# A change to a kernel

A Trainium2 kernel in Tile for eight cores. Each change is traced through the code before it is run; then its result is given, and at the end why.

## The inputs

From the reference program:

~~~python
D_MODEL = 1024
BATCH = 1
SEQ = 512
DEPTH = 2
N_HEADS_A = 8
D_COMP_A = 32
D_V_A = 2 * D_COMP_A
WIDTH_A = N_HEADS_A * D_V_A
ROPE_DIMS = D_COMP_A // 4
ROPE_THETA = 500000.0
Q_BLOCK = 128
WIDTH_B = 512
CONV_WIDTH = 31
N_GROUPS_C = 4
GROUP_C = 128
WIDTH_C = N_GROUPS_C * GROUP_C
N_BRANCH = 3
IN_WIDTH = 3 * WIDTH_A + 2 * WIDTH_B + WIDTH_C
D_FF = -(-8 * D_MODEL // (3 * 256)) * 256
EPS = 1e-6
kernel_name = 'hybrid_diffattn_conformer_fnet_gated'
_drawn_inputs = setup_float32
def setup_float32(seed: int = 0) -> dict:
    key = jax.random.key(0)
    ks = jax.random.split(key, 24)
    f32 = jnp.float32
    L, D = DEPTH, D_MODEL
    def nrm(k, shape, scale):
        return jax.random.normal(k, shape, f32) * scale
    return {
        'x': nrm(ks[0], (BATCH, SEQ, D), 1.0),
        'norm1_g': 1.0 + nrm(ks[1], (L, D), 0.02),
        'w_in': nrm(ks[2], (L, D, IN_WIDTH), D ** -0.5),
        'qnorm_g': 1.0 + nrm(ks[3], (L, D_COMP_A), 0.02),
        'knorm_g': 1.0 + nrm(ks[4], (L, D_COMP_A), 0.02),
        'lambda_q1': nrm(ks[5], (L, D_COMP_A), 0.1),
        'lambda_k1': nrm(ks[6], (L, D_COMP_A), 0.1),
        'lambda_q2': nrm(ks[7], (L, D_COMP_A), 0.1),
        'lambda_k2': nrm(ks[8], (L, D_COMP_A), 0.1),
        'subln_g': 1.0 + nrm(ks[9], (L, D_V_A), 0.02),
        'w_proj_a': nrm(ks[10], (L, WIDTH_A, D), WIDTH_A ** -0.5),
        'conv_w': nrm(ks[11], (L, CONV_WIDTH, WIDTH_B), CONV_WIDTH ** -0.5),
        'conv_b': nrm(ks[12], (L, WIDTH_B), 0.02),
        'conv_ln_g': 1.0 + nrm(ks[13], (L, WIDTH_B), 0.02),
        'conv_ln_b': nrm(ks[14], (L, WIDTH_B), 0.02),
        'w_proj_b': nrm(ks[15], (L, WIDTH_B, D), WIDTH_B ** -0.5),
        'w_proj_c': nrm(ks[16], (L, WIDTH_C, D), WIDTH_C ** -0.5),
        'w_gate': nrm(ks[17], (L, D, N_BRANCH * D), D ** -0.5),
        'b_gate': nrm(ks[18], (L, N_BRANCH * D), 0.02),
        'w_out': nrm(ks[19], (L, D, D), D ** -0.5),
        'norm2_g': 1.0 + nrm(ks[20], (L, D), 0.02),
        'w_ffn_in': nrm(ks[21], (L, D, 2 * D_FF), D ** -0.5),
        'w_ffn_out': nrm(ks[22], (L, D_FF, D), D_FF ** -0.5),
    }
def setup_float32(seed=0):
    import zlib
    import numpy as np
    out = dict(_drawn_inputs(seed))
    spreads = {}
    factors = {'qnorm_g': 4.694,
     'knorm_g': 6.361,
     'lambda_k2': 3.086,
     'subln_g': 4.676,
     'conv_b': 3.154,
     'conv_ln_g': 5.307,
     'conv_ln_b': 5.81,
     'b_gate': 8.0,
     'norm2_g': 3.223}
    for name, (base, spread) in spreads.items():
        noise = np.random.default_rng([zlib.crc32(name.encode()), seed]).standard_normal(out[name].shape)
        drawn = base * np.exp(spread * noise) if base else spread * noise
        out[name] = __import__('jax').numpy.asarray(drawn.astype(out[name].dtype))
    for name, factor in factors.items():
        out[name] = (out[name] * factor).astype(out[name].dtype)
    return out
def setup_inputs():
    return {k: jnp.asarray(v).astype(jnp.bfloat16) for k, v in setup_float32(0).items()}
~~~

## The kernel

This version passes the check below. Parts that the changes do not touch are left out, as marked.

~~~python
import math
import numpy as np
import ml_dtypes
import concourse.bass as bass
from concourse import mybir
AF = mybir.ActivationFunctionType
ALU = mybir.AluOpType
AX = mybir.AxisListType
BF = mybir.dt.bfloat16
F32 = mybir.dt.float32
I32 = mybir.dt.int32
EPS = 1e-6
E = mybir.EngineType
S = 512
NC_ = 2
T = S // NC_
# ... lines 17 to 43 left out
def kernel(tc, ins, outs):
# ... lines 45 to 53 left out
    with tc.sbuf_pool(name="w", bufs=1) as wp, tc.sbuf_pool(name="wk", bufs=2) as wk, tc.sbuf_pool(name="w1", bufs=1) as w1, \
# ... lines 55 to 57 left out
        def mm_t(shape, dt=F32):
            return pmm.tile(shape, dt, name="mm", tag="mm")
# ... lines 60 to 75 left out
        with tc.collective(replica_groups=G8, shared_outs=[t[:] for t in {id(t): t for t in rb.values()}.values()], sems=NSEM) as cc:
# ... lines 77 to 174 left out
            def run(g, n=10 ** 6):
                for _ in range(n):
                    if next(g, None) is None:
                        break
            def later(n, g):
                for _ in range(n):
                    yield 1
                yield from g
            def steps(g, n):
                for _ in range(n):
                    if next(g, None) is None:
                        return
                    yield 1
# ... lines 188 to 190 left out
            def par(*gens):
                gens = list(gens)
                while gens:
                    gens = [g for g in gens if next(g, None) is not None]
# ... lines 195 to 225 left out
            def busy(ps, n):
                N = ps.shape[-1]
                for _ in range(n):
                    PE.matmul(ps, wz[:, 0:128], wz[:, 0:N], start=True, stop=True)
            psd = mm_t([128, 512])
            busy(psd[:], 8)
# ... lines 232 to 276 left out
            def small_params():
                psm = sm_t([128, 32], BF)
                PE.transpose(psm[:], sm[:], ident[0:32, 0:32])
                V.tensor_copy(smT[:], psm[:])
                V.tensor_scalar(smh[:], psm[:], 0.5, None, op0=ALU.mult)
                V.tensor_copy(smT[0:64, 17:23], smT[64:128, 17:23])
                V.tensor_copy(smh[0:64, 17:23], smh[64:128, 17:23])
# ... lines 284 to 291 left out
            def tap_diag(l):
# ... lines 293 to 295 left out
                dgw.append(d)
            def lam_params():
                prow = mm_t([128, 384])
# ... lines 299 to 326 left out
            rbc = [rbc0[:, c * T:(c + 1) * T] for c in range(NC_)]
            xown = [xo[c][:] for c in range(NC_)]
            def qk_in(l, c):
                w, X = W[l], xq[c]
                P1 = mm_t([128, NB, 128])
# ... lines 332 to 389 left out
            def tk(c, qk3):
                for t_, dstT in ((1, kT), (0, qT)):
                    pk = at_t([128, 2, T], BF)
                    for j in range(2):
                        for b in range(NB):
                            PE.transpose(pk[0:96, j, b * 128:(b + 1) * 128], qk3[:, b, 2 * t_ + j, :], ident)
                    if t_:
                        V.tensor_copy(dstT[0:96, :, c * T:(c + 1) * T], pk[0:96])
                    else:
                        A.activation(dstT[0:96, :, c * T:(c + 1) * T], pk[0:96], AF.Copy)
            def v_in(l, c):
                w, X = W[l], xin[c]
                Pv = mm_t([128, NB, 64])
                for b in range(NB):
                    for k in range(8):
                        PE.matmul(Pv[:, b, :], X[:, k, b * 128:(b + 1) * 128], w["win"][:, k, 128:192], start=(k == 0), stop=(k == 7))
                return Pv
            def v_post(c, Pv):
                V.tensor_tensor(vt[:, c * NB:(c + 1) * NB, 0:64], Pv[:], rsc[c].unsqueeze(2).to_broadcast([128, NB, 64]), op=ALU.mult)
            def glu_pe(l, c):
                w, X = W[l], xin[c]
                P3 = mm_t([128, T])
                for k in range(8):
                    PE.matmul(P3[:], w["win"][:, k, 192:320], X[:, k, :], start=(k == 0), stop=(k == 7))
                return P3
            def glu_a(c, P3):
                sg = wk.tile([128, T], F32, name="glu_s")
                V.tensor_tensor(sg[:], P3[:], rbc[c], op=ALU.mult)
                th = wk.tile([64, T], F32, name="glu_t")
                A.activation(th[:], sg[64:128, :], AF.Tanh, scale=0.5)
                return sg, th
            def glu_b(c, sg, th):
                V.scalar_tensor_tensor(gpad[0:64, 15 + c * T:15 + (c + 1) * T], th[:], 1.0, sg[0:64, :], op0=ALU.add, op1=ALU.mult)
                A.activation(gpad[64:128, 14 + c * T:14 + (c + 1) * T], gpad[0:64, 15 + c * T:15 + (c + 1) * T], AF.Copy)
            def four_in(l, c):
                four_act(c, four_pe(l, c))
            def four_pe(l, c):
                w, X = W[l], xin[c]
                P2 = mm_t([128, NB, 128])
                for b in range(NB):
                    for k in range(8):
                        PE.matmul(P2[:, b, :], X[:, k, b * 128:(b + 1) * 128], w["win"][:, k, 320:448], start=(k == 0), stop=(k == 7))
                return P2
            def four_act(c, P2):
                rs, b0 = rsc[c], c * NB
                for b in range(NB):
                    A.activation(ft[:, b0 + b, :], P2[:, b, :], AF.Copy, scale=rs[:, b:b + 1])
            def conv(l, cvs):
                P4 = mm_t([128, T])
                busy(P4[:], 3)
                for j in range(16):
                    for c in range(2):
                        PE.matmul(P4[64 * c:64 * c + 64, :], dgw[l][:, j, :], gpad[:, 2 * j + c * T:2 * j + (c + 1) * T], start=(j == 0), stop=(j == 15))
                    yield 1
                cv = w1.tile([128, T], F32, name="cv")
                cvb = w1.tile([128, T], BF, name="cvb")
                cq = w1.tile([128, T], BF, name="cq")
                cbias = smT[:, 17 + l:18 + l]
                A.activation(cvb[:], P4[:], AF.Identity, bias=cbias)
                A.activation(cq[:], P4[:], AF.Square, bias=cbias)
                A.activation(cv[:], P4[:], AF.Identity, bias=cbias)
                cvs.append((cv, cvb, cq))
            def conv_stat(l, cvb, cq):
                pst = sm_t([128, NB, 2, 2])
                for b in range(NB):
                    f = slice(b * 128, b * 128 + 128)
                    PE.matmul(pst[:, b, 0, :], cvb[:, f], hsel, start=True, stop=True)
                    PE.matmul(pst[:, b, 1, :], cq[:, f], hsel, start=True, stop=True)
                cst = wk.tile([128, 8], F32, name="cst")
                li_ = V.tensor_scalar(cst[:].rearrange("p (c b t) -> p c b t", c=2, b=NB), pst[:].rearrange("p b t c -> p c b t"), 1.0 / 512, None, op0=ALU.mult)
                xchg(rb["cs", l][:], cst[:], repeat="R p f -> S p R f")
                held[:] = [li_]
                load_wfi(l)
                load_wfo(l)
            def fourier(l):
                P5 = mm_t([128, 512])
# ... lines 466 to 471 left out
                P6 = mm_t([128, 256])
# ... lines 473 to 498 left out
            def ln_apply(l, cv):
                ps = sm_t([128, 2, T])
                busy(ps[:].rearrange("p a f -> p (a f)"), 1)
                for i in range(2):
                    for b in range(4):
                        spread(ps[64 * (b // 2):64 * (b // 2) + 64, i, (b % 2) * 128:(b % 2) * 128 + 128], lnh, 4 * i + b, 64)
                yield 1
                yn = w1.tile([128, T], F32, name="yn")
                V.tensor_tensor(yn[:], cv[:], ps[:, 0, :], op=ALU.mult)
                yield 1
                V.tensor_tensor(yn[:], yn[:], ps[:, 1, :], op=ALU.subtract)
                yield 1
                V.tensor_scalar(yn[:], yn[:], smh[:, 19 + l:20 + l], smh[:, 21 + l:22 + l], op0=ALU.mult, op1=ALU.add)
                yt = w1.tile([128, T], F32, name="yt")
                A.activation(yt[:], yn[:], AF.Tanh)
                yield 1
                for c in range(NC_):
                    p = slice(64 * c, 64 * c + 64)
                    V.scalar_tensor_tensor(pay_ab[c][64:128, :], yt[p, :], 1.0, yn[p, :], op0=ALU.add, op1=ALU.mult)
                    yield 1
            def attn_s(c, b, mx, pool):
                for j in range(2):
                    pS = pool([128, 512])
                    PE.matmul(pS[:], qT[0:96, j, (c * NB + b) * 128:(c * NB + b + 1) * 128], kT[0:96, j, :], start=True, stop=True)
                    V.tensor_reduce(mx[:, j, b:b + 1], pS[:], axis=AX.X, op=ALU.max)
# ... lines 524 to 529 left out
            def attn_sx(ps, mx, b):
                for j in range(2):
                    V.tensor_reduce(mx[:, j, b:b + 1], ps[j][:], axis=AX.X, op=ALU.max)
            def attn_x(c, mx):
                V.tensor_scalar(mxt[c][:, :, 0], mx[:].rearrange("p j b -> p (j b)"), -1.0, None, op0=ALU.mult)
# ... lines 535 to 585 left out
            def attn_out(l, c, ab_):
                pa = (sm_t if c else at_t)([128, T], BF)
                for b in range(NB):
                    PE.transpose(pa[0:64, b * 128:(b + 1) * 128], ab_[:, b, :], ident)
                V.tensor_copy(pay_ab[c][0:64, :], pa[0:64, :])
            def send_ab(l, c):
                xchg(rb["ab", l, c][:], pay_ab[c][:], repeat="R p f -> S p R f")
            def po_t(shape):
                return ppo.tile(shape, F32, name="po", tag="po")
            def gzs(l, gs, P7):
                for g, p in zip(gs, P7):
                    gate_post(l, *g, p)
                    yield 1
            def gate_pe(l, c, br, pool=None):
                P7 = (pool or at_t)([128, T])
                for k in range(8):
                    PE.matmul(P7[:], W[l]["wg"][:, k, br * 128:(br + 1) * 128], xin[c][:, k, :], start=(k == 0), stop=(k == 7))
                return P7
            def gate_post(l, c, br, P7):
                gz = wk.tile([128, T], F32, name="gz")
                V.tensor_tensor(gz[:], P7[:], rbc[c], op=ALU.mult)
                A.activation(gts[c][:, br, :], gz[:], AF.Tanh, scale=0.5, bias=smh[:, 11 + 3 * l + br:12 + 3 * l + br])
            def gz(l, c, P7, br0=0):
                for i in range(len(P7)):
                    gate_post(l, c, br0 + i, P7[i])
                    yield 1
                    yield 1
            def proj_c(l, c):
                yc = mm_t([128, T])
# ... lines 615 to 621 left out
            def proj(l, c):
                w = W[l]
                rab = rb["ab", l, c]
                ya, yb = mm_t([128, T]), mm_t([128, T])
# ... lines 626 to 669 left out
            def rstd_b(h, name):
                o = wp.tile([128, T], F32, name=f"rb_{name}")
                bcast(h, NB, o[:])
                return o
            def ffn_in(l, c, i, nb=0):
                X, w = rb["x2", l, c], W[l]["wfi"]
                M = 128 if i < 2 else 96
                pg = (at_t if c else mm_t)([128, 2, T])
                busy(pg[:].rearrange("p a f -> p (a f)"), nb)
# ... lines 679 to 694 left out
            def ffn_out(l, c, mid, last=[]):
                w = W[l]["wfo"]
                ao = wk.tile([128, 8, T] if l == 0 else [128, NB, 8, 128], BF, name=f"ao{l}", tag="ao")
                for q in range(4):
                    pf = (mm_t, at_t)[q % 2]([128, 512])
# ... lines 700 to 712 left out
                        last[:] = [V.tensor_copy(o, pf[:])]
                    else:
                        A.activation(o, pf[:], AF.Copy)
                    yield 1
                    if l == 1 and q % 2:
                        b = q // 2
                        xchg(rb["a2", l, c][:, :, b * 128:(b + 1) * 128], ao[:, b], rearrange="R p S f -> S p R f")
                if l == 0:
                    xchg(rb["a2", l, c][:], ao[:], rearrange="R p S f -> S p R f")
            def ffn_out_b(mid):
                w = W[0]["wfo"]
                ao = wk.tile([128, NB, 8, 128], BF, name="ao0b", tag="ao")
                for q in range(4):
                    b, h = q // 2, q % 2
                    pf = (mm_t, at_t)[q % 2]([128, 4, 128])
                    for j in range(4):
                        for i in range(3):
                            M = 128 if i < 2 else 96
                            mb = 4 * h + j
                            PE.matmul(pf[:, j, :], w[0:M, i, mb * 128:(mb + 1) * 128], mid[0:M, i, b * 128:(b + 1) * 128], start=(i == 0), stop=(i == 2))
                    if q % 2:
                        V.tensor_copy(ao[:, b, 4 * h:4 * h + 4, :], pf[:])
                    else:
                        A.activation(ao[:, b, 4 * h:4 * h + 4, :], pf[:], AF.Copy)
                    yield 1
                    if h:
                        xchg(rb["a2", 0, 1][:, :, b * 128:(b + 1) * 128], ao[:, b], rearrange="R p S f -> S p R f")
            def next_x_b(b, x3, xsq, r2h, xo2):
                f = slice(b * 128, b * 128 + 128)
                l3 = mm_t([128, 128])
                for R in range(8):
                    PE.matmul(l3[:], ident, rb["a2", 0, 1][:, R, f], start=(R == 0), stop=(R == 7))
                l4 = wk.tile([128, 128], F32, name="l4b")
                V.scalar_tensor_tensor(l4[:], l3[:], 2.0, r2h[:, f], op0=ALU.mult, op1=ALU.mult)
                V.tensor_tensor(x3[:, f], l4[:], xo2[:, f], op=ALU.add)
                x3p = wk.tile([128, 128], BF, name="x3pb")
                A.activation(x3p[:], x3[:, f], AF.Copy, scale=smT[:, 8:9])
                xchg(rb["x3", 1][:, :, f], x3p[:], repeat="R p f -> S p R f")
                A.activation(xsq[:, f], x3[:, f], AF.Square)
            def ffn_sum(l, c):
                l3 = mm_t([128, T])
                for R in range(8):
                    PE.matmul(l3[:], ident, rb["a2", l, c][:, R, :], start=(R == 0), stop=(R == 7))
                return l3
            def next_x(c, l3, r2h, xo2):
                l4 = wk.tile([128, T], F32, name="l4")
                V.scalar_tensor_tensor(l4[:], l3[:], 2.0, r2h[:], op0=ALU.mult, op1=ALU.mult)
                x3 = wk.tile([128, T], F32, name=f"x3o_{c}", tag=f"xr{c}")
                V.tensor_tensor(x3[:], l4[:], xo2[:], op=ALU.add)
                x3p = wk.tile([128, T], BF, name="x3p")
                i = A.activation(x3p[:], x3[:], AF.Copy, scale=smT[:, 8:9])
                xchg(rb["x3", c][:], x3p[:], repeat="R p f -> S p R f")
                return x3
            def tok_b(xo2):
                xb = wk.tile([128, T], BF, name="xb")
                A.activation(xb[:], xo2[:], AF.Copy)
                return xb
            def tok_x(xb):
                px = ppo.tile([128, NC_, NB, 128], BF, name="po", tag="po")
                for c in range(NC_):
                    for b in range(NB):
                        PE.transpose(px[:, c, b, :], xb[c][:, b * 128:(b + 1) * 128], ident)
                xk = wk.tile([128, NC_, NB, 128], F32, name="xtk", tag="rbx")
                A.activation(xk[:], px[:], AF.Copy)
                return [xk[:, c] for c in range(NC_)]
            def final(c, b, r2, xk):
                l3 = (at_t if b else mm_t)([128, 128])
                for R in range(8):
                    PE.matmul(l3[:], ident, rb["a2", 1, c][:, R, b * 128:(b + 1) * 128], start=(R == 0), stop=(R == 7))
                fo = wk.tile([128, 128], BF, name="fo")
                V.scalar_tensor_tensor(fo[:], l3[:], r2[:, b:b + 1], xk[:, b, :], op0=ALU.mult, op1=ALU.add)
                rfo = rb["mg", 1, c][:].rearrange("p r f -> p (r f)").rearrange("p (b r f) -> p b r f", b=NB, r=8)[:, b]
                xchg(rfo, fo[:], repeat="R p f -> S p R f")
                t0 = c * T + b * 128
                outs_q.append((t0, rfo))
            def flush(after=None):
                for t0, rfo in outs_q:
                    d = nc.sync.dma_start(out=out[0, t0:t0 + 128, :], in_=rfo.rearrange("p r f -> p (r f)"))
                    held[:] = [after] if after is not None else []
                    hold(d)
# ... lines 793 to 826 stand in the diff
                attn_pv(0, 1, pe1, po0)
                pe0 = attn_e(1, 0)
                ab0 = wk.tile([128, NB, 64], BF, name="attb")
                ab1 = wk.tile([128, NB, 64], BF, name="attb")
                n0 = attn_n(l, 0, po0, ab0)
                run(n0, 5)
                pe1 = pexp_t(1)
                eg = attn_eg(1, 1, pe1)
                run(eg, 1)
                f6 = fourier(l)
# ... lines 837 to 842 stand in the diff
                    run(f6, 1)
# ... lines 844 to 850 stand in the diff
                    run(f6, 1)
# ... lines 852 to 872 stand in the diff
                if l == 0:
                    P7.append(gate_pe(l, *gs[3]))
                    gate_post(l, *gs[1], P7[1])
                gate_post(l, *gs[2], P7[2])
                ya, yb = proj(l, 0)
                m0 = gated_ab(0, ya, yb)
                gate_post(l, *gs[3], P7[3])
                merge(l, 0, m0, proj_c(l, 0))
                if l == 0:
                    P7.append(gate_pe(l, *gs[4], pool=po_t))
                    gate_post(l, *gs[4], P7[4])
                ya, yb = proj(l, 1)
                if l == 0:
                    P7.append(gate_pe(l, *gs[5]))
                yc = proj_c(l, 1)
                m0 = gated_ab(1, ya, yb)
                if l == 0:
                    gate_post(l, *gs[5], P7[5])
                merge(l, 1, m0, yc)
            def layer_tiles():
                return (w1.tile([128, 4, 128], BF, name="ft"), [w1.tile([128, T], BF, name=f"pay_ab{c}") for c in range(NC_)],
                        [w1.tile([128, 3, T], F32, name=f"gts{c}") for c in range(NC_)])
            def second_half(l):
                vr = [vr_t(f"{l}2{c}") for c in range(2)]
                xo2, sq = [], []
                P8 = [mm_t([128, T]) for c in range(2)]
                busy(P8[0][:], 4)
                xo2.append(wout(l, 0, P8[0]))
                sq.append(stat_sq(xo2[0][:]))
                busy(P8[1][:], 8)
                stat(sq[0], rb["s2", l, 0])
                xo2.append(wout(l, 1, P8[1]))
                sq.append(stat_sq(xo2[1][:]))
                xb = [tok_b(xo2[c]) for c in range(2)] if l else None
                mids = [wk.tile([128, 3, T], BF, name=f"mid{c}") for c in range(2)]
                pg0 = ffn_in(l, 0, 0, 2)
                run(rstd(rb["s2", l, 0], vr[0][0], vr[0][1], vr[0][2], 0.5))
                stat(sq[1], rb["s2", l, 1], at_t)
                if l == 0:
                    load_win(1)
                    load_wg(1)
                r2h = [rstd_b(vr[0][2], f"{l}20")]
                xk = tok_x(xb) if l else None
                r1 = rstd(rb["s2", l, 1], vr[1][0], vr[1][1], vr[1][2], 0.5)
                pg1 = ffn_in(l, 0, 1)
                A0 = [ffn_act(i, mids[0], pg, r2h[0]) for i, pg in ((0, pg0), (1, pg1))]
                run(A0[0], 1)
                run(r1, 3)
                par(A0[0], steps(r1, 2))
                pg2 = ffn_in(l, 0, 2)
                A0.append(ffn_act(2, mids[0], pg2, r2h[0]))
                run(A0[1], 1)
                par(A0[1], r1)
                run(A0[2], 1)
                pg0 = ffn_in(l, 1, 0)
                r2h.append(rstd_b(vr[1][2], f"{l}21"))
                run(A0[2])
                a0 = ffn_act(0, mids[1], pg0, r2h[1])
                run(a0, 1)
                fo = ffn_out(l, 0, mids[0])
                run(fo, 2)
                run(a0)
                run(fo)
                pg1 = ffn_in(l, 1, 1)
                pg2 = ffn_in(l, 1, 2)
                A1 = [ffn_act(1, mids[1], pg1, r2h[1]), ffn_act(2, mids[1], pg2, r2h[1])]
                if l:
                    run(A1[0], 2)
                    run(A1[1], 1)
                    run(A1[0])
                    final(0, 0, vr[0][1], xk[0])
                    run(A1[1])
                    final(0, 1, vr[0][1], xk[0])
                else:
                    par(A1[0], later(1, A1[1]))
                l3 = ffn_sum(l, 0) if l == 0 else None
                return xo2, vr, r2h, mids, xk, l3
            ft, pay_ab, gts = layer_tiles()
            x_in(0)
            x_stat(0)
            x_vx(0)
            for k in range(8):
                w_hilo(k)
            gqk_in()
            x_in(1)
            x_stat(1)
            x_vx(1)
            h0 = hl_t(4)
            xr = chain(rsqrt(vx[:], rs0[:], 4), hilo(h0, rs0[:], 4, 1.0))
            P1 = [qk_in(0, 0)]
            tap_params()
            sq = [qk_sq(P1[0])]
            x_g(0, range(4))
            P1.append(qk_in(0, 1))
            q3 = [q3_t(0), q3_t(1)]
            qc = [qk_chain(0, 0, P1[0], sq[0], q3[0])]
            par(steps(qc[0], 6), xr)
            sq.append(qk_sq(P1[1]))
            qc.append(qk_chain(0, 1, P1[1], sq[1], q3[1]))
            x_g(0, range(4, 8))
            bcast(h0, 4, rbc0[:])
            lam = lam_params()
            run(lam, 1)
            x_g(1, range(8))
            tap_diag(0)
            tap_diag(1)
            Pv0 = v_in(0, 0)
            gl0 = glu_pe(0, 0)
            def glu0():
                g0 = glu_a(0, gl0)
                yield 1
                v_post(0, Pv0)
                yield 1
                glu_b(0, *g0)
            gg = glu0()
# ... lines 988 to 1004 stand in the diff
            fo = ffn_out_b(mids[1])
            run(fo, 2)
            stat(stat_sq(x3[0][:]), rb["s3", 0])
            run(fo)
            xq = xin = [rb["x3", c][:] for c in range(2)]
            ft, pay_ab, gts = layer_tiles()
            vr3 = [vr_t(f"3{c}") for c in range(2)]
            vxc, rsc, rbc = [v[0][:] for v in vr3], [v[1][:] for v in vr3], []
            P1 = [qk_in(1, 0)]
            sq = [qk_sq(P1[0])]
            q3 = [q3_t(0), q3_t(1)]
            rc = rstd(rb["s3", 0], *vr3[0], 1.0)
            run(rc, 2)
            qc = qk_chain(1, 0, P1[0], sq[0], q3[0])
            x3.append(wk.tile([128, T], F32, name="x3o_1", tag="xr1"))
            sq3 = wk.tile([128, T], BF, name="xsq")
            next_x_b(0, x3[1], sq3, r2h[1], xo2[1])
            gl0 = glu_pe(1, 0)
            Pv0 = v_in(1, 0)
            par(steps(rc, 5), steps(qc, 5))
            next_x_b(1, x3[1], sq3, r2h[1], xo2[1])
            busy(mm_t([128, T])[:], 8)
            par(rc, steps(qc, 4))
            stat(sq3, rb["s3", 1])
            load_proj(1)
            load_wo(1)
            rbc.append(rstd_b(vr3[0][2], "30")[:])
            run(qc, 3)
            v_post(0, Pv0)
            P1.append(qk_in(1, 1))
            sq.append(qk_sq(P1[1]))
            g0 = glu_a(0, gl0)
            run(qc)
            rc = rstd(rb["s3", 1], *vr3[1], 1.0)
            run(rc, 2)
            qc = qk_chain(1, 1, P1[1], sq[1], q3[1])
            par(steps(rc, 2), steps(qc, 2))
            tk(0, q3[0])
            P2 = four_pe(1, 0)
            par(steps(rc, 5), steps(qc, 5))
            four_act(0, P2)
# ... lines 1046 to 1069 stand in the diff
            for b in range(NB):
                final(1, b, vr[1][1], xk[1])
            flush()
~~~

## The check

Each version is built for the chip and then run in the instruction-level simulator with its race detector on. The run must end, and the outputs must be finite and agree with the reference within bounds. A version can fail by a data race, a semaphore race, a deadlock, NaN or inf, wrong values, a read of memory that it has not written, or a refusal by the build. The simulator fills memory that was never written with NaN and refuses most reads of bytes that still belong to an earlier tile. Tile gives a tile its slot at its first write; tiles of one tag take their slots in the order in which the code first writes them, while other ready work may be reordered; a deadlock over slots is found when the kernel is built.

## Change 1, to the kernel above

~~~diff
--- before.py
+++ after.py
@@ -793,34 +793,32 @@
                 outs_q.clear()
             outs_q = []
             lnh = wp.tile([128, 2, 8], BF, name="lnh")
-            def mixers(l, gl1, fill, fill2=None):
+            def mixers(l, early, fill, fill2):
                 mx = [wk.tile([128, 2, NB], F32, name=f"mx{c}") for c in range(2)]
+                cvs = []
+                cg = conv(l, cvs)
                 run(attn_s(0, 0, mx[0], at_t))
-                gl1()
+                early()
+                run(cg, 5)
                 run(attn_s(0, 1, mx[0], at_t))
+                attn_x(0, mx[0])
+                run(cg, 5)
                 S10 = attn_sp(1, 0, at_t)
-                attn_x(0, mx[0])
                 fill()
                 attn_r(0, attn_m(0))
+                run(cg)
+                cv, cvb, cq = cvs[0]
                 attn_sx(S10, mx[1], 0)
-                cvs = []
-                cg = conv(l, cvs)
-                run(cg, 3)
                 pe0 = pexp_t(0)
                 eg = attn_eg(0, 0, pe0)
                 run(eg, 1)
                 run(attn_s(1, 1, mx[1], mm_t))
                 attn_x(1, mx[1])
+                conv_stat(l, cvb, cq)
                 run(eg)
-                run(cg, 3)
                 pe1 = attn_e(0, 1)
-                run(cg, 4)
                 attn_r(1, attn_m(1))
-                if fill2:
-                    fill2()
-                run(cg)
-                cv, cvb, cq = cvs[0]
-                conv_stat(l, cvb, cq)
+                fill2()
                 ln_chain(l)
                 po0 = ppo.tile([128, NB, 2, 72], F32, name="po", tag="po")
                 attn_pv(0, 0, pe0, po0)
@@ -837,6 +835,8 @@
                 gs = [(0, 0), (0, 1), (0, 2), (1, 0), (1, 1), (1, 2)] if l == 0 else [(0, 2), (1, 0), (1, 1), (1, 2)]
                 P7 = [gate_pe(l, *gs[0], pool=mm_t)]
                 run(eg)
+                la = ln_apply(l, cv)
+                run(la, 1)
                 if l == 0:
                     four_in(l, 0)
                 else:
@@ -844,7 +844,10 @@
                 po1 = ppo.tile([128, NB, 2, 72], F32, name="po", tag="po")
                 attn_pv(1, 0, pe0, po1)
                 attn_pv(1, 1, pe1, po1)
-                par(n0, later(2, gzs(l, gs, P7[:1])))
+                par(n0, steps(la, 3), later(2, gzs(l, gs, P7[:1])))
+                attn_out(l, 0, ab0)
+                run(la)
+                send_ab(l, 0)
                 if l == 0:
                     four_in(l, 1)
                 else:
@@ -852,21 +855,13 @@
                     P7.append(gate_pe(l, *gs[1], pool=mm_t))
                 n1 = attn_n(l, 1, po1, ab1)
                 run(n1, 5)
-                la = ln_apply(l, cv)
-                run(la, 1)
-                attn_out(l, 0, ab0)
                 run(f6, 2)
                 P7.append(gate_pe(l, *gs[len(P7)]))
-                par(steps(la, 3), steps(n1, 5))
-                run(la, 1)
-                send_ab(l, 0)
+                run(n1, 5)
                 run(f6)
                 if l:
                     gate_post(l, *gs[1], P7[1])
                 P7.append(gate_pe(l, *gs[len(P7)]))
-                if l:
-                    busy(mm_t([128, T])[:], 14)
-                run(la)
                 run(n1)
                 attn_out(l, 1, ab1)
                 send_ab(l, 1)
@@ -988,17 +983,16 @@
             par(qc[0], steps(qc[1], 7), later(4, steps(lam, 1)))
             run(gg, 2)
             tk(0, q3[0])
+            run(qc[1], 2)
+            run(gg)
+            run(qc[1], 2)
+            gl1 = glu_pe(0, 1)
+            run(qc[1], 1)
+            g1_ = glu_a(1, gl1)
             run(qc[1])
-            run(gg)
-            gl1 = glu_pe(0, 1)
-            busy(mm_t([128, T])[:], 6)
+            glu_b(1, *g1_)
             tk(1, q3[1])
-            g1_ = glu_a(1, gl1)
-            def glu1():
-                glu_b(1, *g1_)
-            def fill0():
-                v_post(1, v_in(0, 1))
-            mixers(0, glu1, fill0, lambda: (small_params(), run(lam)))
+            mixers(0, lambda: None, lambda: v_post(1, v_in(0, 1)), lambda: (small_params(), run(lam)))
             x_own()
             xo2, vr, r2h, mids, _, l3 = second_half(0)
             x3 = [next_x(0, l3, r2h[0], xo2[0])]
@@ -1046,24 +1040,20 @@
             glu_b(0, *g0)
             gl1 = glu_pe(1, 1)
             Pv1 = v_in(1, 1)
+            par(rc, steps(qc, 4))
+            rbc.append(rstd_b(vr3[1][2], "31")[:])
             P7 = [gate_pe(1, 0, 0), gate_pe(1, 0, 1, pool=po_t)]
-            par(rc, steps(qc, 5))
+            run(qc, 1)
+            g1_ = glu_a(1, gl1)
+            run(qc)
+            glu_b(1, *g1_)
+            tk(1, q3[1])
             gate_post(1, 0, 0, P7[0])
-            run(qc)
-            tk(1, q3[1])
+            v_post(1, Pv1)
             xown = [x3[0][:], x3[1][:]]
-            g_ = []
-            def glu1():
-                rbc.append(rstd_b(vr3[1][2], "31")[:])
-                g_.append(four_pe(1, 1))
-                g_.append(glu_a(1, gl1))
-                four_act(1, g_[0])
             def fill1():
-                glu_b(1, *g_[1])
-                v_post(1, Pv1)
-            def fill2():
-                gate_post(1, 0, 1, P7[1])
-            mixers(1, glu1, fill1, fill2)
+                four_in(1, 1)
+            mixers(1, lambda: None, fill1, lambda: gate_post(1, 0, 1, P7[1]))
             xo2, vr, r2h, mids, xk, l3 = second_half(1)
             flush()
             run(ffn_out(1, 1, mids[1]))
~~~

### Trace

1. The diff, hunk by hunk.
 - Hunk 1, head of `mixers`: the conv generator `cg` is made first and run 5 + 5 + the rest around `attn_s`, `attn_x`, `attn_sp` and `fill()`. `conv_stat` moves up behind `attn_x(1, ...)`. `fill2()` moves behind `attn_r(1, ...)`, after the whole conv. This touches tags `mm` (P4), `at`, `sm` (pst, psm), and `gpad`, `dgw`, `smT`, `cv/cvb/cq`.
 - Hunk 2: `la = ln_apply` and its first step move in front of the Fourier input. Tag `sm`.
 - Hunk 3: `attn_out(l, 0, ab0)`, the last of `la` and `send_ab(l, 0)` move in front of `four_in(l, 1)` and `run(f6, 2)`.
 - Hunk 4: the old copies and a 14-matmul `busy` go.
 - Hunk 5, layer 0 caller: `glu_a`/`glu_b` for half 1 come before `mixers`; a 6-matmul `busy` goes. `early` is empty, `fill` is `v_post(1, v_in(0, 1))`, `fill2` is `small_params(), run(lam)`.
 - Hunk 6, layer 1 caller: `rstd_b(... "31")`, `glu_a`, `glu_b` and `v_post` come before `mixers`; `four_in(1, 1)` becomes `fill`.

2. Conv operands. Does conv, started earlier, still find all of `gpad`? The matmul reads `gpad[:, 2 * j + c * T:2 * j + (c + 1) * T]`, so c = 1 needs columns from 256 upward. Their writer is `glu_b(1, *g1_)`. In layer 0 it now stands just before `tk(1, q3[1])`, ahead of `mixers(0, ...)`; in layer 1 it likewise precedes `mixers(1, ...)`. `dgw[l]` is appended by `tap_diag(0)` and `tap_diag(1)` well before. The matmul operands are in place.

3. Conv trips. The generator yields after each j. The first `run(cg, 5)` opens P4, issues `busy(P4[:], 3)` and does j = 0..4, with `start` true at j = 0. The second does j = 5..9. `run(cg)` does j = 10..15, with `stop` at j = 15, and then resumes past the loop. That last resumption makes `cv`, `cvb` and `cq`, issues three activations out of P4 and appends to `cvs`, so `cvs[0]` exists at the next line. The two column halves write different quadrants, 0-63 and 64-127, so one half's start does not clear the other's bits; the Trainium skill (PSUM) states the clearing is per bank and written quadrants.

4. What else do those three activations read? Each takes `bias=cbias`, and `cbias = smT[:, 17 + l:18 + l]`. For l = 0 that is column 17 of `smT` on 128 partitions. The writers printed are in `small_params`: `V.tensor_copy(smT[:], psm[:])`, then `V.tensor_copy(smT[0:64, 17:23], smT[64:128, 17:23])`. When does `small_params` run in layer 0?

5. In the old order: `run(cg, 3)`, `run(cg, 3)`, `run(cg, 4)` makes j = 0..9; then `if fill2: fill2()` calls `small_params()`; only then does `run(cg)` finish j = 10..15 and issue the activations. The copy into `smT` is written ahead of its read.

6. In the new order for `mixers(0, ...)`: `fill()` is `v_post(1, v_in(0, 1))`, which does not touch `smT`. `early()` is `lambda: None`. `run(cg)` after `attn_r(0, attn_m(0))` issues the three activations with `bias=smT[:, 17:18]`. Then come `attn_s(1, 1)`, `conv_stat`, `run(eg)`, `attn_e(0, 1)`, `attn_r(1, ...)`, and only then `fill2()`, where `small_params()` first writes `smT`. The read stands in the code before the write.

7. Could scheduling rescue it? Tile's dependencies follow traced order: a write traced after a read is a WAR that must wait for the read. So the copy is held behind the activations, not the reverse. Could `smT` be filled earlier by another line? The only printed call of `small_params` is the lambda of `mixers(0)`, and the printed prologue (`x_in` to `glu0`) never names it; lines 284 to 291 are left out, but `small_params` writes the whole tile, and both the old placement and the conv tail waiting for it agree with its being the first write. In layer 1 `smT` is long since written, so only layer 0 is affected.

8. What does the early read find? Tile gives a tile its slot at the first write, and `smT` has had none at that point. The activation reads a tile with no written bytes behind it; if an address were given, its content would be NaN and would run into `cvb`, `cq`, `cv`.

9. `conv_stat` placement: `pst` (`sm`) is read by one `tensor_scalar` before the exchange. `psm` now follows it in the same tag, and its two readers follow at once. No slot circle arises from that pair.

10. The `mm` tag: in layer 0, P4 is held while `fill()` takes one `Pv`, released by `v_post`, itself independent of P4. In layer 1 the old callers held gl1, Pv1 and P2 together; the new one holds P4 beside P2, with Pv1 already released by `v_post(1, Pv1)`. How long `prow` lives, and the bank counts, are in left-out lines; the printed ones show no circle.

11. Layer 1 prologue: `par(rc, steps(qc, 4))` runs `rc` out before `rstd_b(vr3[1][2], "31")`, so `rbc[1]` exists before `glu_a(1, gl1)`. P7[0] in `at` survives across `tk(1, ...)`; the `pk` tiles release through their own copies, so this closes. P7[1] in `po` is read in `fill2()`, before `po0` is first written.

12. `ln_apply` reads `smh` columns 19 and 21 after `fill2()`, which writes them, and `lnh` after `ln_chain(l)`. The trips of `la` are 1 + 3 + rest, so `pay_ab[0]` and `pay_ab[1]` are complete ahead of `send_ab(l, 0)`, with `attn_out(l, 0, ab0)` before it. These moves hold.

13. Weighing: slots and exchanges show nothing on the printed lines. The fault met on every schedule is the conv bias read of `smT` in layer 0 ahead of its first write by `small_params`. It should stop as a read of memory nobody has written, whether caught by the framework at the tile or by the simulator; NaN spreading from it is the second possibility.

Verdict before the run: it reads memory that it has not written, or goes out of bounds (chance of passing: 4 in 100).

### Result

The version read memory that it had not written, or went out of bounds.

~~~text
concourse.bass_interp.WorkerFailure: Worker process crashed during simulation: 1 (exit code 1), 2 (exit code 1), 3 (exit code 1), 4 (exit code 1), 5 (exit code 1), 6 (exit code 1), 7 (exit code 1), 8 (exit code 1)
Worker 1 raised RuntimeError: Attempt to read data for sbuf tensor smT_233 (id: 57) accessed memory that's uninitialized
(The other workers' errors are in this exception's `raised`, and on stderr.)
~~~

## Trying a fix

Steps 4 to 7 found it: the message's `smT_233 (id: 57)` is the `smT` whose column 17 is `cbias` in layer 0, read in the last resumption of `cg` before `fill2()` reaches `small_params()`. The empty `early` callback runs before `cg` starts, so it can supply the write; `run(lam)` stays.

~~~diff
--- before.py
+++ after.py
@@ -993,5 +993,5 @@
             glu_b(1, *g1_)
             tk(1, q3[1])
-            mixers(0, lambda: None, lambda: v_post(1, v_in(0, 1)), lambda: (small_params(), run(lam)))
+            mixers(0, small_params, lambda: v_post(1, v_in(0, 1)), lambda: run(lam))
             x_own()
             xo2, vr, r2h, mids, _, l3 = second_half(0)
~~~

Both copies into `smT` now stand before the three conv activations, and `smh` is filled before `ln_apply`. `psm` again precedes `pst` in tag `sm`, with its readers directly behind it, and `lam` is at the same trip as before. The risk left is a hidden second fault: P4 held beside `Pv` in `mm`, or the earlier exchanges of `conv_stat` and `send_ab` against left-out semaphore lines. The first resembles the passing version's P4 and `pS`. Chance of passing: 80 in 100.

The patched version passed the check.

The pass confirms that `smT` is written in time, and it shows neither of the two risks that the forecast named; the patched version was not run on a chip. It cures the fault: the copy now stands ahead of the read, and the conv keeps its earlier place. It gives up only the late place of `small_params`. Calling it in the layer 0 caller just ahead of `mixers(0, ...)` would also put the copy ahead of the read (not run). What step 10 says of `prow` leans on the left-out lines of `lam_params`.

## Why change 1 failed

The rule is how Tile tracks dependencies: they follow the order in which the code writes instructions, so a read written before a tile's first write gets no wait on that write. Before the change, `fill2()` stood in front of the last `run(cg)`, and that protected these lines.

A chip would be harmed: it would add whatever bytes lay there as the conv bias and give wrong values without an error (not run).

The trace in hindsight. The forecast of the trace was right, and steps 4 to 7 decided it.

Step 1 is wrong that `fill2()` moves behind `attn_r(1, ...)`: it stood there before, and the conv moved ahead of it. Where it lists `glu_a`/`glu_b` for half 1 in layer 0 as coming before `mixers`, that holds of the new order, but only `glu_b` was moved there; `glu_a` stood ahead of `mixers` already. Step 2 names `glu_b(1, *g1_)` as the writer of `gpad` from column 256 upward, but its writes begin at column 271, or 270 on partitions 64-127; the columns just below are written by half 0's `glu_b`, and the padding columns from 527 to 541, which the conv also reads, have their writer in left-out lines. Step 12 calls `pay_ab[1]` complete ahead of `send_ab(l, 0)`, but its rows 0-63 are written later, by `attn_out(l, 1, ab1)`; this is harmless, since `send_ab(l, 0)` reads only `pay_ab[0]`.

One step is unsupported: step 11 puts P7[0] in `at`, which fits `gate_pe`'s default pool, but "the `pk` tiles release through their own copies, so this closes" leaves out the `at` slot count, which is not printed. It is a guess, not a closure.

Step 7 rests on left-out lines for `smT` having no earlier writer; the result settles that doubt. Steps 9 and 10 lean on unprinted pool depths too. A deadlock over slots is found when the kernel is built, and the failing version was built and reached the simulator, so none followed from steps 9 to 11. The patched version does not test step 9's order, because it puts `psm` ahead of `pst` again. Step 13's alternative of NaN did not occur: the simulator refused the read first.

To carry over. When a generator's tail is drained earlier, list every tile that the tail reads, and check that the call which writes the bytes it reads, here a callback passed in by the caller, still stands before it.
